# A change to a kernel

A Trainium2 kernel in Tile. Each change is traced through the code before it is run; then its result is given, and at the end why.

## The inputs

From the reference program:

~~~python
D_MODEL = 1024
BATCH = 1
SEQ = 256
DEPTH = 1
N_MIXERS = 2
EPS = 1e-6
ATT_Q_HEADS = 16
ATT_KV_HEADS = 4
ATT_GROUP = ATT_Q_HEADS // ATT_KV_HEADS
ATT_HEAD_DIM = 64
WINDOW = 128
ATT_BLOCK = 128
REL_BUCKETS = 32
REL_MAX_DIST = 128
RET_HEADS = 4
RET_QK_DIM = D_MODEL // RET_HEADS
RET_V_DIM = 2 * RET_QK_DIM
RET_CHUNK = 128
ROPE_BASE = 10000.0
FFN_HIDDEN = -(-8 * D_MODEL // (3 * 256)) * 256
DEPTH_2 = 2
GRID_W = 64
CTX_LEN = 256
LN_EPS = 1e-5
HEAD_DIM = 64
N_HEADS_A = D_MODEL // (2 * HEAD_DIM)
V_DIM = 2 * HEAD_DIM
QK_W = N_HEADS_A * 2 * HEAD_DIM
V_W = N_HEADS_A * V_DIM
ATTN_OUT = V_W
ATTN_SCALE = HEAD_DIM ** -0.5
Q_BLOCK = 128
ROPE_AXIS_PAIRS = HEAD_DIM // 4
CHUNK = 128
SGU_GROUPS = 4
SGU_W = D_MODEL // 2
SGU_GC = SGU_W // SGU_GROUPS
AB_IN = 2 * QK_W + V_W + 2 * SGU_W
AB_OUT = ATTN_OUT + SGU_W
AB_SPLITS = [QK_W, 2 * QK_W, 2 * QK_W + V_W, 2 * QK_W + V_W + SGU_W]
POOL_WINDOWS = (2, 4, 8, 16)
N_POOL_GROUPS = len(POOL_WINDOWS)
P_HEADS = 8
def setup_inputs(seed=0):
    out = dict(first_inputs(seed))
    for name, value in second_inputs(seed + 1).items():
        if name != "x":
            out[name + "_2"] = value
    return out
def setup_inputs(seed=0):
    import zlib
    import numpy as np
    out = dict(_drawn_inputs(seed))
    spreads = {}
    factors = {'att_sink': 64.0,
     'mix_norm_pre': 3.535,
     'mix_norm_post': 2.702,
     'ffn_norm_post': 3.246,
     'ada_b_2': 2.995,
     'diff_lam_2': 5.476,
     'diff_norm_g_2': 23.652,
     'sgu_ln_g_2': 22.225,
     'sgu_ln_b_2': 45.488,
     'sgu_b_2': 7.431,
     'pool_scale_2': 4.878}
    for name, (base, spread) in spreads.items():
        noise = np.random.default_rng([zlib.crc32(name.encode()), seed]).standard_normal(out[name].shape)
        drawn = base * np.exp(spread * noise) if base else spread * noise
        out[name] = __import__('jax').numpy.asarray(drawn.astype(out[name].dtype))
    for name, factor in factors.items():
        out[name] = (out[name] * factor).astype(out[name].dtype)
    return out
~~~

## The kernel

This version passes the check below. Parts that the changes do not touch are left out, as marked.

~~~python
import math
from contextlib import ExitStack
import numpy as np
import concourse.bass as bass
import concourse.tile as tile
from concourse import mybir
from concourse._compat import with_exitstack
F32 = mybir.dt.float32
F32R = mybir.dt.float32r
F16 = mybir.dt.float16
I32 = mybir.dt.int32
U32 = mybir.dt.uint32
# ... lines 13 to 15 left out
P = 128
# ... lines 17 to 19 left out
FFT = 22
# ... lines 21 to 28 left out
C_MPRE, C_MPOST, C_FPRE, C_FPOST = 0, 8, 16, 24
C_AB1, C_AB2 = 32, 80
# ... lines 31 to 36 left out
class _Weights:
    def __init__(self, plan, load, split):
        self.plan, self.load, self.split = plan, load, split
        self.raw, self.parts = {}, {}
        self.loaded = self.done = self.used = 0
    def load_to(self, n):
        while self.loaded < min(n, len(self.plan)):
            self.raw[self.loaded] = self.load(self.plan[self.loaded][1])
            self.loaded += 1
# ... lines 46 to 60 left out
def _plan(t):
    p = [(("q", j), t["att_q"][j], "pool") for j in range(8)]
    p += [(("o", k), t["att_o"][k], ("big", "big pool")[k % 2] if k >= 8 - O_TAIL else "pool" if k % 2 else None) for k in range(8)]
# ... lines 64 to 69 left out
    for li in range(2):
        if li == 1:
            p += [(("pi", k), t["pool_in"][k], "pool" if k == 0 else None) for k in range(8)]
            p += [(("pg", k), t["pool_grp"][k], "big") for k in range(2)]
# ... lines 74 to 82 left out
TAIL = 4
NEXT = 3
O_TAIL = 2
BIG = ("big", "big")
# ... lines 87 to 97 left out
def tile_two_blocks(ctx: ExitStack, tc: tile.TileContext, t: dict, taps=None):
    nc = tc.nc
    ctx.enter_context(nc.allow_non_contiguous_dma(reason="bias table and small rows"))
    taps = taps or {}
    const = ctx.enter_context(tc.tile_pool(name="const", bufs=1))
    p_t4 = ctx.enter_context(tc.tile_pool(name="t4", bufs=4))
    p_raw = ctx.enter_context(tc.tile_pool(name="raw", bufs=5))
    p_hi = ctx.enter_context(tc.tile_pool(name="hi", bufs=3))
    p_lo = ctx.enter_context(tc.tile_pool(name="lo", bufs=3))
    p_h = ctx.enter_context(tc.tile_pool(name="hT", bufs=1))
    p_big = ctx.enter_context(tc.tile_pool(name="big", bufs=7))
    p_s1 = ctx.enter_context(tc.tile_pool(name="s1", bufs=5))
    p_sm = ctx.enter_context(tc.tile_pool(name="sm", bufs=16))
    p_c8 = ctx.enter_context(tc.tile_pool(name="c8", bufs=6))
    p_pk = ctx.enter_context(tc.tile_pool(name="pk", bufs=1))
    ps_mm = ctx.enter_context(tc.tile_pool(name="mm", bufs=8, space=bass.MemoryType.PSUM))
    p_dr = ctx.enter_context(tc.tile_pool(name="dr", bufs=1, space=bass.MemoryType.DRAM))
    ctx.enter_context(tc.manual_schedule())
    adma = nc.scalar.dma_start
    vec, act, pool, pe, dma = nc.vector, nc.scalar, nc.gpsimd, nc.tensor, nc.sync.dma_start
    def tap(name, src, view=None):
        if name in taps:
            dma(out=taps[name] if view is None else view(taps[name]), in_=src)
# ... lines 121 to 139 left out
    def big(dt=F32):
        return p_big.tile([P, 4096], dt, tag="big", name="big")
    def big_T(dt, n=16):
        b = big(dt).rearrange("p (k n) -> p k n", n=NTOK)
        return [b[:, i * n:(i + 1) * n, :] for i in range(16 // n)]
    def hT_tiles():
        return (p_h.tile([P, KD, NTOK], F32R, tag="hTh", name="hTh"),
                p_h.tile([P, KD, NTOK], F32R, tag="hTl", name="hTl"))
    def chunks_of(x):
        return [x[:, i // 2, (i % 2) * 512:(i % 2) * 512 + 512] for i in range(4)]
    def load(src):
        r = p_raw.tile([P, 1024], F32, tag="raw", name="raw")
        dma(out=r, in_=src)
# ... lines 153 to 157 left out
    def split(r, eng):
        if eng and "big" in eng:
            if not spare:
                b = big(F32R).rearrange("p (z c) -> p z c", z=4)
# ... lines 162 to 175 left out
    def gemm_t(out, w, hT):
        wh, wl = [x.rearrange("p (k c) -> p k c", c=P) for x in w]
        mm3(out, [(wh[:, k, :], wl[:, k, :], hT[0][:, k, :], hT[1][:, k, :]) for k in range(KD)])
    def gemm_n(acc, sT, w, first, last, halves=(0, 1)):
        (sh, sl), (wh, wl) = sT, w
        cs = [slice(c * 512, c * 512 + 512) for c in range(2)]
        for hf in halves:
# ... lines 183 to 190 left out
    def ramp(left, tail):
        if tail < TAIL:
            return LOOK if left > tail else left
        return min(left + NEXT - 1, LOOK + max(0, tail + 4 - left))
    def gemm_rows(acc, sTs, keys, first=True, pumps=0, tail=2):
        n = len(sTs)
        for k in range(n - tail):
            gemm_n(acc, sTs[k], W.use(keys[k], ramp(n - k, tail)), first and k == 0, False)
            pump(pumps)
        return [(sTs[k], W.use(keys[k], ramp(n - k, tail))) for k in range(n - tail, n)]
    def gemm_tail(acc, tail, hf):
        tk = slice(hf * P, hf * P + P)
        for c in range(2):
            cs = slice(c * 512, c * 512 + 512)
            for i, ((sh, sl), (wh, wl)) in enumerate(tail):
                o = acc[hf * 2 + c]
                pe.matmul(o, lhsT=sh[:, tk], rhs=wh[:, cs], start=False, stop=False)
                pe.matmul(o, lhsT=sh[:, tk], rhs=wl[:, cs], start=False, stop=False)
                pe.matmul(o, lhsT=sl[:, tk], rhs=wh[:, cs], start=False, stop=(i == len(tail) - 1))
# ... lines 210 to 220 left out
    pending = []
    def pump(n):
        while n > 0 and pending:
            try:
                next(pending[0])
                n -= 1
            except StopIteration:
                pending.pop(0)
    def drain():
        pump(10 ** 6)
    mods = [const.tile([P, 48], F32, name=f"mod{i}") for i in range(4)]
    def ada(w, row, mod, bcol, chunks, group=8, loaded=None, also=None):
        chunks = list(chunks)
        nxt = None if loaded else load(w[chunks[0]])
        for i, j in enumerate(chunks):
            if loaded:
                r = loaded[i]
            else:
                r = nxt
                if i + 1 < len(chunks):
                    nxt = load(w[chunks[i + 1]])
            todo = [(r, row, mod)]
            if also:
                todo.insert(0, (also[2], *also[:2]))
            for o, c, m in todo:
                vec.scalar_tensor_tensor(out=o, in0=r, scalar=1.0, in1=c, op0=OP.mult, op1=OP.mult,
                                         accum_out=m[:, j:j + 1])
                if m is not mod:
                    yield
            if j % group == group - 1:
                s = slice(j - group + 1, j + 1)
                for o, c, m in todo:
                    vec.tensor_tensor(out=m[:, s], in0=m[:, s], in1=cols[:, bcol + s.start:bcol + s.stop], op=OP.add)
            yield
# ... lines 255 to 257 left out
    def row_of(col8):
# ... lines 259 to 263 left out
        dma(out=d, in_=o)
# ... lines 265 to 274 left out
    def row_dma(src):
        r = t4()
        dma(out=r, in_=src.partition_broadcast(P))
# ... lines 278 to 335 left out
    def rms_scale(chunks):
        ss = sm(2)
        for i in range(2):
            act.activation(out=s1(512), in_=chunks[i], func=AF.Square, scale=D ** -0.5, accum_out=ss[:, i:i + 1])
        v = sm(1)
        vec.scalar_tensor_tensor(out=v, in0=ss[:, 0:1], scalar=EPS, in1=ss[:, 1:2], op0=OP.add, op1=OP.add)
        r = sm(1)
        pool.tensor_tensor(out=r, in0=v, in1=mhalf[:, 0:1], op=OP.pow)
        return r
    def rms_mul(src, dst, hf, r):
        c, d = [chunks_of(z)[hf * 2:hf * 2 + 2] for z in (src, dst)]
        act.activation(out=d[0], in_=c[0], func=AF.Copy, scale=r)
        vec.tensor_scalar(out=d[1], in0=c[1], scalar1=r, scalar2=None, op0=OP.mult)
    def rms_half(src, dst, hf):
        rms_mul(src, dst, hf, rms_scale(chunks_of(src)[hf * 2:hf * 2 + 2]))
    def rms_rows(acc, row, hf):
        r = rms_scale(acc[hf * 2:hf * 2 + 2])
        y = [s1(512) for _ in range(2)]
        for i in range(2):
            vec.tensor_tensor(out=y[i], in0=acc[hf * 2 + i], in1=row[:, i * 512:i * 512 + 512], op=OP.mult)
        return y, r
    def rms_residual(yr, X, hf):
        y, r = yr
        for i, x in enumerate(chunks_of(X)[hf * 2:hf * 2 + 2]):
            vec.scalar_tensor_tensor(out=x, in0=y[i], scalar=r, in1=x, op0=OP.mult, op1=OP.add)
# ... lines 361 to 371 left out
    def ln_acc(acc, grow, X, i, stats):
        x, c = chunks_of(X)[i], i % 2
# ... lines 374 to 386 left out
    def ln_norm(X, n, i, rn, eng):
        x, o, (r, nb) = chunks_of(X)[i], chunks_of(n)[i], rn
# ... lines 389 to 398 left out
    def T_room():
        b = big()
        return [b[:, 512 * q:512 * q + 512] for q in range(4)]
    def ln_last(acc, tail, grow, X, n, lgrow, lbrow, store):
        st_ = [new_stats() for _ in range(2)]
        xc, nn = chunks_of(X), chunks_of(n)
# ... lines 405 to 409 left out
        gemm_tail(acc, tail, 0)
# ... lines 411 to 415 left out
        gemm_tail(acc, tail, 1)
# ... lines 417 to 430 left out
    def ln_residual(acc, tail, grow, X, n, out, mid=None):
        st_ = [new_stats() for _ in range(2)]
        gemm_tail(acc, tail, 0)
# ... lines 434 to 440 left out
        gemm_tail(acc, tail, 1)
# ... lines 442 to 461 left out
    def affine(X, n, lgrow, lbrow, engines):
        for i, (xc, nn) in enumerate(zip(chunks_of(X), chunks_of(n))):
# ... lines 464 to 469 left out
    xn = big().rearrange("p (z s d) -> p z s d", z=2, s=2)
    X, N = xn[:, 0], xn[:, 1]
    xspill = p_dr.tile([NTOK, D], F32, name="xspill")
    crow = t4()
# ... lines 474 to 478 left out
    for s in range(2):
        dma(out=X[:, s, :], in_=t["x"][s * P:s * P + P, :])
    dma(out=kst[:, 0:256], in_=t["kst"][:, 0:256])
    dma(out=crow, in_=t["c"].partition_broadcast(P))
    dma(out=rb, in_=t["rel_bias"])
    dma(out=oh[0:32, :], in_=t["relhot"][0:32, :])
    dma(out=msk[0:16, :], in_=t["relhot"][32:48, :])
    dma(out=cols[:, 0:C_AB2], in_=t["cols"][:, 0:C_AB2])
    order, early, kvw = [], [], big()
    for q in range(4):
        a = big().rearrange("p (c k) -> p c k", c=4)
        for i, j in enumerate((8 + 2 * q, 2 * q)):
            dma(out=a[:, 2 * i:2 * i + 2, :], in_=t["ada1"][j:j + 2].rearrange("c p k -> p c k"))
            order += [j, j + 1]
        early += [a[:, i, :] for i in range(4)]
        dma(out=kvw[:, q * 1024:q * 1024 + 1024], in_=t["att_kv"][q])
    W.load_to(W.used + 2)
    dma(out=sink, in_=t["sink"].partition_broadcast(P))
    mhalf = const.tile([P, 2], F32, name="mhalf")
    vec.memset(mhalf, -0.5)
    mod1 = mods[0]
    first = ada(t["ada1"], crow, mod1, C_AB1, order, 2, early)
    ident = kst[:, K_ID:K_ID + P]
    rev = kst[:, K_REV:K_REV + P]
    cosT = kst[:, K_COS:K_COS + P].rearrange("p (s f) -> p s f", s=2)
    sinT = kst[:, K_SIN:K_SIN + P].rearrange("p (s f) -> p s f", s=2)
    cand_iota = kst[:, K_CAND:K_CAND + NCAND]
    bs = T_banks()
    for hf in range(2):
        rms_half(X, N, hf)
        T_half(bs, N, hf)
        if hf == 0:
            silu_row(crow)
    b = mm([P, 512])
    pe.matmul(b[0:16, :], lhsT=rb, rhs=oh[0:32, :], start=True, stop=True)
    hT = hT_tiles()
    B2 = big()
    qT = B2[:, 0:2048].rearrange("p (j n) -> p j n", n=NTOK)
    kT = B2[:, 2048:2560].rearrange("p (j n) -> p j n", n=NTOK)
    vR = B2[:, 2560:3072].rearrange("p (s c) -> p s c", c=NTOK)
    kv = B2[:, 3072:4096].rearrange("p (s c) -> p s c", c=512)
    acc = [mm([P, 512]) for _ in range(2)]
    s1c = const.tile([P, 8], F32, name="s1c")
    kvs, fs = {}, {}
    def kv_prep(k2):
        j = k2 * 2
        kvs[k2] = split(kvw[:, k2 * 1024:k2 * 1024 + 1024], "pool")
        for i in range(4):
            if i == 2 and k2:
                kv_T(k2 - 1, None, vec)
                kv_mm(k2 - 1)
            next(first)
        vec.scalar_tensor_tensor(out=s1c[:, j:j + 2], in0=mod1[:, 8 + j:10 + j], scalar=1.0,
                                 in1=cols[:, C_MPRE + j:C_MPRE + j + 2], op0=OP.add, op1=OP.mult)
    def kv_T(k2, eng, lo):
        if eng:
            fs[k2] = s1(512)
        for hf in range(2):
            T_part(bs, fs, k2, hf, s1c, mod1[:, 0:8], hT, eng, eng, lo)
    def kv_mm(k2):
        wh, wl = kvs[k2]
        for kk in range(2):
            k = k2 * 2 + kk
            w = slice(kk * 512, kk * 512 + 512)
            for hf in range(2):
                tk = slice(hf * P, hf * P + P)
                pe.matmul(acc[hf], lhsT=hT[0][:, k, tk], rhs=wh[:, w], start=(k == 0), stop=False)
                pe.matmul(acc[hf], lhsT=hT[0][:, k, tk], rhs=wl[:, w], start=False, stop=False)
                pe.matmul(acc[hf], lhsT=hT[1][:, k, tk], rhs=wh[:, w], start=False, stop=(k == 7))
    for k2 in range(4):
        kv_prep(k2)
        if k2 == 1:
            vec.tensor_tensor(out=msk[0:16, :], in0=b[0:16, :], in1=msk[0:16, :], op=OP.add)
            adma(out=btab, in_=msk[0:16, :])
        kv_T(k2, act, None)
    W.ahead(0)
    kv_T(3, None, vec)
    W.ahead(2)
    kv_mm(3)
    dma(out=kst[:, 256:], in_=t["kst"][:, 256:])
    dma(out=cols[:, C_AB2:], in_=t["cols"][:, C_AB2:])
    biases = [big()[:, 0:8 * 384].rearrange("p (h k) -> p h k", k=384) for _ in range(2)]
    bt = btab[:, :]
    for i in range(2):
        if i:
            W.load_to(W.used + 2)
        dma(out=biases[i], in_=bass.AP(tensor=bt.tensor, offset=bt.offset + 8 * i * 512,
                                       ap=[[1, P], [512, 8], [1, 384]]))
    def q_tile(j):
        b = mm([P, NTOK])
        gemm_t(b, W.use(("q", j), 1), hT)
        act.activation(out=qT[:, j, :], in_=b, func=AF.Copy, scale=0.125)
    for hf in range(2):
        act.activation(out=kv[:, hf, :], in_=acc[hf], func=AF.Copy)
    q_tile(0)
    b = mm([P, 2, NTOK])
    for j in range(2):
        for hf in range(2):
            pe.matmul(b[:, j, (1 - hf) * P:(2 - hf) * P], lhsT=kv[:, hf, j * P:j * P + P], rhs=rev, start=True, stop=True)
    act.activation(out=kT, in_=b, func=AF.Copy)
    b = mm([P, 2, NTOK])
    for hf in range(2):
        pe.matmul(b[:, 1 - hf, :], lhsT=rev, rhs=kv[:, hf, 256:512], start=True, stop=True)
    act.activation(out=vR, in_=b, func=AF.Copy)
    pending.append(ada(t["ada1"], crow, mod1, C_AB1, range(16, 40)))
    oTh, oTl = big_T(F32R, 8)
    pT_all = big()
    pT_buf = [pT_all[:, 512 * i:512 * i + 512].rearrange("p (s q) -> p s q", q=NTOK) for i in range(8)]
    st = {}
    def a_scores(u):
        j, par = divmod(u, 2)
        kt, g = j // 4, j % 4
        head = (2 * kt + par) * 4 + g
        pr = slice(64 * par, 64 * par + 64)
        sk = sink[:, head:head + 1]
        b = mm([P, 2, NTOK])
        for hf in range(2):
            pe.matmul(b[:, hf, :], lhsT=qT[pr, j, hf * P:hf * P + P], rhs=kT[pr, kt, :], start=True, stop=True)
        lg = s1(512).rearrange("p (s q) -> p s q", q=NTOK)
        for hf in range(2):
            vec.tensor_tensor(out=lg[:, hf, :], in0=b[:, hf, :],
                              in1=biases[head // 8][:, head % 8, P * hf:P * hf + NTOK], op=OP.add)
        m = sm(2)
        vec.tensor_reduce(out=m, in_=lg, axis=AX, op=OP.max)
        nm = sm(2)
        vec.tensor_scalar(out=nm, in0=m, scalar1=sk, scalar2=-1.0, op0=OP.max, op1=OP.mult)
        st["l", u] = lg, nm, sk
    def a_exp(u):
        lg, nm, sk = st.pop(("l", u))
        dn = sm(4)
        for hf in range(2):
            act.activation(out=lg[:, hf, :], in_=lg[:, hf, :], func=AF.Exp, bias=nm[:, hf:hf + 1],
                           accum_out=dn[:, hf:hf + 1])
        act.activation(out=dn[:, 2:4], in_=nm, func=AF.Exp, bias=sk)
        st["e", u] = lg, dn
    def a_norm(u):
        lg, dn = st.pop(("e", u))
        rc = sm(2)
        vec.tensor_tensor(out=rc, in0=dn[:, 0:2], in1=dn[:, 2:4], op=OP.add)
        vec.reciprocal(out=rc, in_=rc)
        vec.tensor_scalar(out=lg[:, 0, :], in0=lg[:, 0, :], scalar1=rc[:, 0:1], scalar2=None, op0=OP.mult)
        act.activation(out=lg[:, 1, :], in_=lg[:, 1, :], func=AF.Copy, scale=rc[:, 1:2])
        st["p", u] = lg
    def a_transpose(u):
        lg = st.pop(("p", u))
        b = mm([P, 2, NTOK])
        for s in range(2):
            for hf in range(2):
                pe.transpose(b[:, s, hf * P:hf * P + P], lg[:, hf, s * P:s * P + P], ident)
        pT = pT_buf[u % 8]
        act.activation(out=pT, in_=b, func=AF.Copy)
        st["t", u] = pT
    def a_values(u):
        j, par = divmod(u, 2)
        pT = st.pop(("t", u))
        if par == 0:
            st["o", j] = mm([P, NTOK])
        o = st["o", j]
        kvh = 2 * (j // 4) + par
        for s in range(2):
            pe.matmul(o[64 * par:64 * par + 64, :], lhsT=vR[:, s, kvh * 64:kvh * 64 + 64], rhs=pT[:, s, :],
                      start=(s == 0), stop=(s == 1))
    def a_out(j):
        hilo(st.pop(("o", j)), oTh[:, j, :], oTl[:, j, :])
    acc_o = []
    def o_tile(k):
        if k == 0:
            acc_o.extend(mm([P, 512]) for _ in range(4))
        gemm_n(acc_o, (oTh[:, k, :], oTl[:, k, :]), W.use(("o", k), 2), k == 0, False)
    for u in range(16 + 6):
        if u == 12:
            prow_c = cmul(mod1[:, 16:24], cols[:, C_MPOST:C_MPOST + 8])
        if 0 <= u - 2 < 16:
            a_norm(u - 2)
        if u < 16:
            a_scores(u)
        if u >= 6 and u % 2 == 0 and (u - 6) // 2 < 8:
            a_out((u - 6) // 2)
        W.ahead(2 if u % 2 else 0)
        if 0 <= u - 3 < 16:
            a_transpose(u - 3)
        if 0 <= u - 4 < 16:
            a_values(u - 4)
        if u < 16:
            a_exp(u)
        if u % 2 == 0 and u // 2 + 1 < 8:
            q_tile(u // 2 + 1)
        if 16 <= u < 22:
            o_tile(u - 16)
        pump((u > 1) + (u > 15))
    acc = acc_o
    prow = row_pe(prow_c)
    tail = gemm_rows(acc, [(oTh[:, k, :], oTl[:, k, :]) for k in range(6, 8)], [("o", k) for k in range(6, 8)], False, tail=O_TAIL)
    drain()
    s2c, b2c = fold(mod1[:, 32:40], mod1[:, 24:32], cols[:, C_FPRE:C_FPRE + 8])
    gemm_tail(acc, tail, 0)
    y0 = rms_rows(acc, prow, 0)
    rms_residual(y0, X, 0)
    rms_half(X, N, 0)
    bs = T_banks()
    gemm_tail(acc, tail, 1)
    T_half(bs, N, 0)
    y1 = rms_rows(acc, prow, 1)
    hT = hT_tiles()
    out, fs = (s2c, b2c, hT), T_room()
    T_part(bs, fs, 0, 0, *out, act, act, pool)
    rms_residual(y1, X, 1)
    T_part(bs, fs, 2, 0, *out, vec, None, None)
    r1 = rms_scale(chunks_of(X)[2:4])
    T_part(bs, fs, 1, 0, *out, act, act, pool)
    T_part(bs, fs, 3, 0, *out, vec, None, None)
    rms_mul(X, N, 1, r1)
    T_part(bs, fs, 2, 0, *out, None, act, pool)
    T_part(bs, fs, 3, 0, *out, None, act, pool)
    T_half(bs, N, 1)
    T_last(bs, fs, out)
    W.ahead(2)
    cT = big_T(F32R, 8)
    CB = big()
    rp = [CB[:, 512 * i:512 + 512 * i] for i in range(4)]
    crow2 = CB[:, 2048:3072]
    ccrow = CB[:, 3072:4096]
    dma(out=ccrow, in_=t["c_ctx"].partition_broadcast(P))
    dma(out=crow2, in_=t["c_2"].partition_broadcast(P))
    for hf in range(2):
        dma(out=N[:, hf, :], in_=t["ctx"][hf * P:hf * P + P, :])
    mod2, mod3, modc = mods[1], mods[2], mods[3]
    pending.append(ada(t["ada2"][0], crow2, mod2, C_AB2, range(0, 16), also=(ccrow, modc, CB[:, 0:1024])))
    pending.append(ada(t["ada1"], crow, mod1, C_AB1, range(40, 48)))
    pending.append(ada(t["ada2"][0], crow2, mod2, C_AB2, range(16, 40)))
    uh, ul = big_T(F32R)[0], big_T(F32R)[0]
    uh2, ul2 = big_T(F32R, 8)
    uT = [(uh[:, j, :], ul[:, j, :]) if j < 16 else (uh2[:, j - 16, :], ul2[:, j - 16, :]) for j in range(FFT)]
    def ff_post(j, b):
        a = s1()
        act.activation(out=a, in_=b[:, 0, :], func=AF.Silu)
        u = s1()
        vec.tensor_tensor(out=u, in0=a, in1=b[:, 1, :], op=OP.mult)
        hilo(u, uT[j][0], uT[j][1])
    prev = None
    for j in range(FFT):
        b = mm([P, 2, NTOK])
        gemm_t(b[:, 0, :], W.use(("fi", j, 0)), hT)
        if j == 0:
            silu_row(ccrow)
            silu_row(crow2)
        if prev is not None:
            ff_post(*prev)
        pump(2 if j < 16 else 1)
        gemm_t(b[:, 1, :], W.use(("fi", j, 1)), hT)
        prev = (j, b)
        if j == 16:
            sc, sh = fold(modc[:, 8:16], modc[:, 0:8])
        if j >= 18:
            bs = T_banks([j - 18])
            for hf in range(2):
                T_half(bs, N, hf)
            T_out(bs, sc, sh, cT)
    ff_post(*prev)
    acc = [mm([P, 512]) for _ in range(4)]
    for k in range(FFT - 4):
        if k == FFT - 6:
            prow = row_of(cmul(mod1[:, 40:48], cols[:, C_FPOST:C_FPOST + 8]))
        gemm_n(acc, uT[k], W.use(("fo", k)), k == 0, False)
        pump(k % 2)
    tail = gemm_rows(acc, uT[-4:], [("fo", k) for k in range(FFT - 4, FFT)], False, 0)
    sc, sh = fold(mod2[:, 8:16], mod2[:, 0:8])
    QB = big()
    qT = QB[:, 0:2048].rearrange("p (h n) -> p h n", n=NTOK)
    gv = QB[:, 2048:3072].rearrange("p (s c) -> p s c", c=512)
    gu = QB[:, 3072:4096].rearrange("p (s c) -> p s c", c=512)
    kT = big().rearrange("p (h n) -> p h n", n=512)
    vA = big().rearrange("p (s c) -> p s c", c=D)
    lam = const.tile([P, 4], F32, name="lam")
    def rope(o, hf):
        x3 = o.rearrange("p (g z f) -> p g z f", z=2, f=32)
        a, bb = x3[:, :, 0, :], x3[:, :, 1, :]
        cs = cosT[:, hf, 0:32].unsqueeze(1).to_broadcast([P, 8, 32])
        sn = sinT[:, hf, 0:32].unsqueeze(1).to_broadcast([P, 8, 32])
        r = t4(512)
        r3 = r.rearrange("p (g z f) -> p g z f", z=2, f=32)
        tb = s1(512).rearrange("p (z g f) -> p z g f", z=2, f=32)
        vec.tensor_tensor(out=tb[:, 0], in0=bb, in1=sn, op=OP.mult)
        vec.tensor_tensor(out=tb[:, 1], in0=a, in1=sn, op=OP.mult)
        vec.tensor_tensor(out=r3[:, :, 0, :], in0=a, in1=cs, op=OP.mult)
        vec.tensor_tensor(out=r3[:, :, 1, :], in0=bb, in1=cs, op=OP.mult)
        pool.tensor_tensor(out=r3[:, :, 0, :], in0=r3[:, :, 0, :], in1=tb[:, 0], op=OP.subtract)
        pool.tensor_tensor(out=r3[:, :, 1, :], in0=r3[:, :, 1, :], in1=tb[:, 1], op=OP.add)
        return r
    def nat_T(r, dst):
        b = mm([P, 4, P])
        for i in range(4):
            pe.transpose(b[:, i, :], r[:, i * P:i * P + P], ident)
        act.activation(out=dst, in_=b, func=AF.Copy)
    todo = []
    def do_next():
        if todo:
            todo.pop(0)()
    def ab_evac(gidx, o4):
        q4 = gidx % 2 * 4
        q5 = gidx % 2 * 512
        if gidx < 4:
            dst, off = (qT, 0) if gidx < 2 else (kT, 256)
            rs = {}
            def rot(hf):
                rs[hf] = rope(o4[hf], hf)
            def ctx_copy(hf):
                rs[2 + hf] = t4(512)
                act.activation(out=rs[2 + hf], in_=o4[2 + hf], func=AF.Copy)
            steps = [lambda: rot(0), lambda: rot(1), lambda: nat_T(rs[0], dst[:, q4:q4 + 4, off:off + P]),
                     lambda: nat_T(rs[1], dst[:, q4:q4 + 4, off + P:off + 2 * P])]
            todo.extend(steps[i] for i in ((0, 2, 1, 3) if gidx == 1 else range(4)))
            if gidx >= 2:
                todo.append(lambda: [ctx_copy(hf) for hf in range(2)])
                todo.append(lambda: [nat_T(rs[2 + hf], dst[:, q4:q4 + 4, hf * P:hf * P + P]) for hf in range(2)])
        elif gidx < 6:
            todo.insert(0, lambda: [act.activation(out=vA[:, (i + 2) % 4, q5:q5 + 512], in_=o4[i], func=AF.Copy)
                                 for i in range(4)])
        else:
            todo.append(lambda: [act.activation(out=(gu if gidx == 6 else gv)[:, hf, :], in_=o4[hf],
                                                func=AF.Gelu_apprx_tanh) for hf in range(2)])
    def ab_group(gidx, pumps=0, lead=0):
        kvg = 2 <= gidx < 6
        if not kvg:
            do_next()
        o4 = {i: mm([P, 512]) for i in ((2, 3) if kvg else ())}
        csrc = [(cT, i - 2, o4[i]) for i in o4]
        def tile_mm(k2, w, srcs):
            wh, wl = w
            for (s, hf, o) in srcs:
                tk = slice(hf * P, hf * P + P)
                for kk in range(2):
# ... lines 811 to 816 left out
        for k2 in range(lead):
            ws.append(W.use(("ab", gidx, k2), 1))
# ... lines 819 to 821 left out
        srcs = [(hT, i, o4[i]) for i in range(2)]
        for k2 in range(4):
# ... lines 824 to 829 left out
            pump(int((k2 + 1) * pumps) - int(k2 * pumps))
# ... lines 831 to 833 left out
    def lam_prep():
        lamv = t4(256)
        dma(out=lamv, in_=t["diff_lam"].partition_broadcast(P))
# ... lines 837 to 851 left out
    def gate_steps():
        sws = s1(512).rearrange("p (g c) -> p g c", c=P)
        dma(out=sws, in_=t["sgu_w"])
        ln = ccrow
        dma(out=ln, in_=t["sgu_ln"].partition_broadcast(P))
        yield
        for hf in range(2):
# ... lines 859 to 863 left out
        for hf in range(2):
# ... lines 865 to 881 left out
    hT = hT_tiles()
    groups = [ab_group(gidx, pumps, 2 * (gidx == AB_ORDER[0])) for gidx, pumps in zip(AB_ORDER, AB_PUMPS)]
    gemm_tail(acc, tail, 0)
    gemm_tail(acc, tail, 1)
    yr = rms_rows(acc, prow, 0)
    rms_residual(yr, X, 0)
# ... lines 888 to 890 left out
    yr = rms_rows(acc, prow, 1)
    rms_residual(yr, X, 1)
    T_half(bs, X, 1)
    next(groups[0])
    T_out(bs, sc, sh, hT, "ab_hx")
    for gidx, g in zip(AB_ORDER[:-1], groups):
# ... lines 897 to 901 left out
        if gidx == 4:
            lam_prep()
            iota_f = t4(512)
            dma(out=iota_f, in_=t["iota"])
# ... lines 906 to 909 left out
    def d_scores(u):
        h, hf = divmod(u, 2)
# ... lines 912 to 914 left out
        for m in range(2):
# ... lines 916 to 918 left out
            bk.append(b)
# ... lines 920 to 951 left out
        h, hf = divmod(u, 2)
# ... lines 953 to 988 left out
    acc = None
# ... lines 990 to 1031 left out
    tail = gemm_rows(acc, [cat[k] for k in ab_out], [("abo", k) for k in ab_out], False, tail=TAIL)
    def peer(li, hT, zacc, mod, before_a, ada_next, after):
        A = {}
        qhb, scr = big(), big()
# ... lines 1036 to 1038 left out
        for i in range(2):
            kt_ = t4()
            dma(out=kt_, in_=t["keys"][li][:, i * 1024:i * 1024 + 1024])
            keys.append(kt_.rearrange("p (g k) -> p g k", k=P))
# ... lines 1043 to 1049 left out
        def q_group(g):
            b = mm([P, NTOK])
            gemm_t(b, W.use(("wq", li, g)), hT)
            return b
        nat = big()[:, 0:2048].rearrange("p (s d) -> p s d", s=2)
# ... lines 1055 to 1061 left out
        def s_group(g):
# ... lines 1063 to 1067 left out
            fill_q.append((2.1, lambda: top16([(sc_[:, hf, g, :], tv[:, hf * 16 + g, :], ti[:, hf * 16 + g, :])
# ... lines 1069 to 1144 left out
        def queue_topk():
            fill_q.append((2.0, lambda: cands(0)))
            fill_q.append((0.5, lambda: cands(1)))
            for h in range(0, 16, 2):
                fill_q.append((1.4, lambda h=h: best(h)))
            fill_q.append((0.3, gates))
            for h in range(18):
                fill_q.append((1.8, lambda h=h: [h < 16 and pick_eq(h), h >= 2 and pick_sum(h - 2)]))
            fill_q.append((2.5, decode))
            fill_q.append((0.5, picks_T))
# ... lines 1155 to 1185 left out
        def queue_g(c):
# ... lines 1187 to 1193 left out
            for i in range(34):
                fill_q.append((1.9, lambda i=i: step(i)))
        a_post = []
        def a_tile(e):
# ... lines 1198 to 1200 left out
            gemm_t(held["a"][:, e % 2, :], w, hT)
            while a_post:
                a_post.pop(0)()
            if e % 2 == 1:
                g, o, b = e // 16, (e % 16) - 1, held.pop("a")
                if g not in A:
                    A[g] = big()
                a_post.append(lambda: act.activation(out=grp(g)[:, o:o + 2, :], in_=b, func=AF.Gelu_apprx_tanh))
# ... lines 1209 to 1219 left out
        def v_tile(e, nxt=True):
# ... lines 1221 to 1227 left out
            if nxt and e % 2 == 0 and e + 2 < P:
                held_next.append(e // 2 + 1)
# ... lines 1230 to 1236 left out
            else:
                tail.append((sT, w))
        held_next, tail = [], []
        for k in range(2, 8):
            gemm_n(zacc, (hT[0][:, k, :], hT[1][:, k, :]), W.use(("wn", li, k)), False, k == 7)
        for i, (c, e) in enumerate(zip(chunks_of(nat), (act, vec, act, vec))):
# ... lines 1243 to 1260 left out
        for e in range(1, 64):
            a_tile(e)
            fill(1.6)
            if ada_next is not None and e >= ADA_AT:
                if e == ADA_AT:
                    pending.append(ada_next())
                pump(e % 2)
# ... lines 1268 to 1274 left out
        acc = [mm([P, 512]) for _ in range(4)]
        for e in range(16):
            v_tile(e, e < 14)
            pump(e % 2)
        for e in range(112, 128):
            a_tile(e)
            pump(e % 2)
# ... lines 1282 to 1287 left out
        for e in range(64, 128):
            if e == 96:
                xn = big().rearrange("p (z s d) -> p z s d", z=2, s=2)
                dma(out=xn[:, 0], in_=xspill.rearrange("(s p) d -> p s d", p=P))
# ... lines 1292 to 1296 left out
            if e < 112:
                pump(e % 2)
        return acc, xn, grow, tail, out
    def early_rows(key, hT):
        zacc, held = [], []
        def rows(hf):
# ... lines 1303 to 1305 left out
            for k in range(2):
                gemm_n(zacc, (hT()[0][:, k, :], hT()[1][:, k, :]), held[k], k == 0, False, (hf,))
        return zacc, rows
    def layer_tail(li, acc, tail, grow, scsh, mod, xn, after, ada_next=None):
        X, n = xn[:, 0], xn[:, 1]
        rows = [row_dma(t[z][2 * li:2 * li + 1, :]) for z in ("ln_g", "ln_b")]
        hT = hT_tiles()
        zacc, q_in = early_rows(lambda k: ("wn", li, k), lambda: hT)
        ln_residual(acc, tail, grow, X, n, (*scsh, hT), q_in)
        W.ahead(2)
        def before_a():
            affine(X, n, *rows, [pool] * 4)
            dma(out=xspill.rearrange("(s p) d -> p s d", p=P), in_=X)
        acc, xn, grow, tail, out = peer(li, hT, zacc, mod, before_a, ada_next, after)
        X, n = xn[:, 0], xn[:, 1]
        rows = [row_dma(t[z][2 * li + 1:2 * li + 2, :]) for z in ("ln_g", "ln_b")]
        if li == 1:
            return ln_last(acc, tail, grow, X, n, *rows, out)
        ln_residual(acc, tail, grow, X, n, *out)
        return xn, rows
    def crow_next():
        row = row_dma(t["c_2"])
        silu_row(row)
        yield from ada(t["ada2"][0], row, mod2, C_AB2, range(40, 48))
        yield from ada(t["ada2"][1], row, mod3, C_AB2 + 48, range(0, 48))
    hT = {}
    zacc, pool_in = early_rows(lambda k: ("pi", k), lambda: hT)
    def to_pool():
        o, o2 = C_LNG + 8, C_LNB + 8
        sc, sh = fold(mod3[:, 8:16], mod3[:, 0:8], cols[:, o:o + 8], cols[:, o2:o2 + 8])
        hT.update(enumerate(hT_tiles()))
        return (sc, sh, hT.values()), pool_in
    xn, rows = layer_tail(0, acc, tail, grow, scsh, mod2, xn, to_pool, crow_next)
    X, N = xn[:, 0], xn[:, 1]
    W.ahead(2)
    PB = big()
    band = PB[:, 0:2048].rearrange("p (s g n) -> p s g n", g=4, n=NTOK)
    dma(out=band, in_=t["band"])
    z = PB[:, 2048:4096].rearrange("p (s d) -> p s d", s=2)
    zc = chunks_of(z)
    mTh, mTl = big_T(F32R, 8)
    gTh, gTl = big_T(F32R, 8)
    acc = zacc
    tail = gemm_rows(acc, [(hT[0][:, k, :], hT[1][:, k, :]) for k in range(2, 8)], [("pi", k) for k in range(2, 8)],
                     False)
    affine(X, N, *rows, [pool] * 4)
    gemm_tail(acc, tail, 0)
    gemm_tail(acc, tail, 1)
# ... lines 1354 to 1378 left out
    for q in range(2):
        wh, wl = [x.rearrange("p (g k e) -> p g k e", k=2, e=NTOK) for x in W.use(("pg", q), 1 - q)]
        for gg in range(2):
# ... lines 1382 to 1387 left out
            gb.append((g, b))
# ... lines 1389 to 1391 left out
    acc = [mm([P, 512]) for _ in range(4)]
    tail = gemm_rows(acc, [(gTh[:, k, :], gTl[:, k, :]) for k in range(8)], [("po", k) for k in range(8)], tail=TAIL)
    def store(i, x):
        dma(out=t["out"][i // 2 * P:i // 2 * P + P, i % 2 * 512:i % 2 * 512 + 512], in_=x)
    layer_tail(1, acc, tail, grow, scsh, mod3, xn, lambda: store)
# ... lines 1397 to 1429 left out
def _layout(i):
# ... lines 1431 to 1436 left out
    out["c"], out["c_2"], out["c_ctx"] = i["c"], i["c_2"], i["c_ctx_2"][None]
    out["ctx"] = i["ctx_2"][0]
# ... lines 1439 to 1443 left out
    out["ada1"] = i["ada_w"][0].T.reshape(48, P, D)
# ... lines 1445 to 1481 left out
~~~

## The check

Each version is built for the chip and then run in the instruction-level simulator with its race detector on. The run must end, and the outputs must be finite and agree with the reference within bounds. A version can fail by a data race, a semaphore race, a deadlock, NaN or inf, wrong values, a read of memory that it has not written, or a refusal by the build. The simulator fills memory that was never written with NaN and refuses most reads of bytes that still belong to an earlier tile. Tile gives a tile its slot at its first write; tiles of one tag take their slots in the order in which the code first writes them, while other ready work may be reordered; a deadlock over slots is found when the kernel is built.

## Change 1, to the kernel above

~~~diff
--- before.py
+++ after.py
@@ -698,10 +698,6 @@
     rp = [CB[:, 512 * i:512 + 512 * i] for i in range(4)]
     crow2 = CB[:, 2048:3072]
     ccrow = CB[:, 3072:4096]
-    dma(out=ccrow, in_=t["c_ctx"].partition_broadcast(P))
-    dma(out=crow2, in_=t["c_2"].partition_broadcast(P))
-    for hf in range(2):
-        dma(out=N[:, hf, :], in_=t["ctx"][hf * P:hf * P + P, :])
     mod2, mod3, modc = mods[1], mods[2], mods[3]
     pending.append(ada(t["ada2"][0], crow2, mod2, C_AB2, range(0, 16), also=(ccrow, modc, CB[:, 0:1024])))
     pending.append(ada(t["ada1"], crow, mod1, C_AB1, range(40, 48)))
@@ -720,11 +716,16 @@
         b = mm([P, 2, NTOK])
         gemm_t(b[:, 0, :], W.use(("fi", j, 0)), hT)
         if j == 0:
+            dma(out=ccrow, in_=t["c_ctx"].partition_broadcast(P))
+            dma(out=crow2, in_=t["c_2"].partition_broadcast(P))
+        if j == 2:
             silu_row(ccrow)
             silu_row(crow2)
         if prev is not None:
             ff_post(*prev)
-        pump(2 if j < 16 else 1)
+        if j == 2:
+            dma(out=N.rearrange('p s d -> p s d'), in_=t['ctx'].rearrange('(s p) d -> p s d', p=P))
+        pump((2 if j < 16 else 1) if j >= 2 else 0)
         gemm_t(b[:, 1, :], W.use(("fi", j, 1)), hT)
         prev = (j, b)
         if j == 16:
~~~

### Trace

1. Hunk one removes four DMAs ahead of the FFN loop: `ccrow`, `crow2` (both slices of `CB`, tag `big`) and two halves of `N`. Hunk two reissues the first two at `j == 0`, moves both `silu_row` calls from `j == 0` to `j == 2`, loads `N` by one DMA at `j == 2`, and changes the loop's pump to 0 for `j` 0 and 1. No PSUM bank or explicit semaphore changes.

2. `N` load. `N` is `xn[:, 1]`, [128, 2, 1024]; the source `(s p) d -> p s d` on `ctx` [256, 1024] gives [128, 2, 1024]. The identity rearrange alters nothing. Partitions come from dim 0 on the SBUF side, as the Trainium skill requires of a DMA. Does it overwrite an `N` still in use? Its last earlier reader is `T_half(bs, N, 1)` before the loop, and Tile orders the write after that read. The next reader is `T_half(bs, N, hf)` at `j >= 18`. That closes.

3. `ccrow` and `crow2`. DMAs are written at `j == 0`, `silu_row` at `j == 2`, and the first `next` on the ada generator at `j == 2`, after both silu calls. Does ada read a row before silu? The generator body starts only with the first pump, and that pump follows. The order holds. `load(w[chunks[0]])` also moves into `j == 2`, harmlessly.

4. Slot order of `CB`. Its first write moves from before the loop to after `W.use(("fi", 0, 0), ...)`. `uh` and `ul` are first written by `ff_post`, at `j == 1`, so `CB` still precedes them. Whether a weight split into `big` now slips ahead depends on left-out plan lines; nothing printed shows a cycle.

5. Pump budget. `drain()` empties `pending` before the FFN, so it begins with three new generators. The first is `ada(..., range(0, 16), also=(ccrow, modc, ...))`. With `also`, `todo` holds modc's entry first, then mod2's. `if m is not mod: yield` gives one yield after modc's column and the trailing `yield` gives another: two per chunk, 32 for 16 chunks. Chunk `i` uses nexts 2i+1 and 2i+2. The group bias add for columns 8 to 15 of both tiles occurs in next 32.

6. The count before the change: `j` 0 to 15 give 32 and `j == 16` gives one more before its fold, so 33 nexts. All 32 are done when `fold(modc[:, 8:16], modc[:, 0:8])` is issued.

7. The count after it: `j` 0 and 1 give 0; `j` 2 to 15 give 14 × 2 = 28; `j == 16` gives 1. Total 29. Next 29 is chunk 14's modc column. Chunk 15's modc column is next 31, and the bias add for 8:16 is next 32. Neither has been issued when the `j == 16` fold runs.

8. Does another writer cover `modc[:, 15]`? `modc` is `mods[3]`, a `const` tile made by `const.tile([P, 48], ...)` with no memset beside it; the only printed writer is this ada, through `accum_out=m[:, j:j + 1]`. `fold` is called directly, not deferred, and its result is assigned there. Tile tracks dependencies in the order traced, so the later write of column 15 cannot feed this earlier read. Column 15 is therefore read unwritten, and columns 8 to 14 lack their bias.

9. What follows from the read. `const` has `bufs=1`, and modc's column has no shown earlier owner, so the bytes hold the NaN fill. `sc` comes from `modc[:, 8:16]`, so its last entry becomes NaN; `T_out(bs, sc, sh, cT)` at `j >= 18` applies it to the context, and `cT` feeds the k and v projections through `ab_group`. Matmul sums over that chunk spread NaN across the context rows.

10. Remaining consumers. `prow` at `k == FFT - 6 = 16` needs `mod1[:, 40:48]`: 32 + 8 = 40 nexts. Available: 29 + 5 (`j` 17 to 21) + 8 (odd `k` below 16) = 42, enough. `fold(mod2[:, 8:16], ...)` needs 32 and comes later, enough. The pace of the 24 chunks of the third generator depends on `AB_PUMPS`, left out.

11. The forecast: DMA placement and shapes hold, but four lost pumps leave the context modulation three nexts short at the fold, on every schedule. An unwritten column of a fresh constant tile enters arithmetic as NaN and spreads toward the output; a flag on the unwritten read itself is the less likely name for the same fault.

Verdict before the run: it produces NaN or inf (chance of passing: 4 in 100).

### Result

The version read memory that it had not written, or went out of bounds.

~~~text
RuntimeError: Attempt to read data for sbuf tensor mod3_98 (id: 9) accessed memory that's partially uninitialized
~~~

## Trying a fix

Steps 7 and 8 found it: `mod3_98` is `mods[3]`, the tile bound to `modc`, and its column 15 is unwritten when `j == 16` folds it. A repair must supply the four lost nexts; two further even pumps keep the late start.

~~~diff
--- before.py
+++ after.py
@@ -729,4 +729,6 @@
         gemm_t(b[:, 1, :], W.use(("fi", j, 1)), hT)
         prev = (j, b)
+        if j in (2, 3):
+            pump(2)
         if j == 16:
             sc, sh = fold(modc[:, 8:16], modc[:, 0:8])
~~~

Iterations 2 and 3 now give four nexts each and 4 to 15 give 24, so 32 by `j == 15` and 33 at the fold, the old count from there on. Pumping in pairs leaves one ada row held in `raw`, as before. The new risk is `raw` slot order among weight loads, plus the later first write of `CB` in `big`; both rest partly on left-out lines. Chance of passing: 84 in 100.

The patched version passed the check.

The patched version passed in the simulator and was not run on a chip. The patch cures the fault: 33 nexts come before the fold, while the late loads and the single `N` load stay. It gives up only the even spread of pumps at `j` 2 and 3. The cause's "must supply the four lost nexts" is too strong: three close the gap from 29 to 32, and the fourth restores the old count. The pass also shows that the forecast's worry over slots in `raw` and `big`, partly a guess at left-out lines, did not come true.

## Why change 1 failed

The rule that decides the case is the check's: a version may not read memory that it has not written. Tile orders a read only after the writes that stand before it in the code, so a write issued by a later `next` cannot serve it.

Before the change, `pump(2 if j < 16 else 1)` from `j == 0` on protected the fold at `j == 16`.

On a chip the values would be wrong too (not run): `fold` would take leftover bytes in column 15 and seven columns without their bias.

The trace in hindsight. The fault was found; the outcome named first was not the one reported. Step 7 decided it, and the recount agrees with steps 5, 6, 7 and 10.

Step 11 is false in "a flag on the unwritten read itself is the less likely name": the run ended on exactly that flag. The read was refused before any arithmetic, so the NaN entry in `sc` that step 9 names, and the entry into arithmetic as NaN that step 11 names, did not occur in this run; the spread after them was never reached.

The message settles step 8's doubt whether another writer covers `modc[:, 15]`: none had written it. Step 4 rested on left-out plan lines; the patched version keeps the late first write of `CB` and passed, so no cycle over slots arose there. Step 10 left the pace of the third generator open because `AB_PUMPS` is left out. The patched version restores the old count, so its pass says nothing of the lower count.

To carry over. When a change delays or drops `pump` calls, count the nexts issued before each direct reader of what the generator writes, at two per chunk where `also` is given. Here the unwritten column was reported at the read itself, before any NaN could spread.
